# A change to a kernel

A Trainium2 kernel in raw Bass. Each change is traced through the code before it is run; then its result is given, and at the end why.

## The inputs

From the reference program:

~~~python
D_MODEL = 1024
BATCH = 1
SEQ = 256
DEPTH = 2
N_MIXERS = 2
N_A = (DEPTH + 1) // 2
N_B = DEPTH // 2
SSM_EXPAND = 2
D_INNER = SSM_EXPAND * D_MODEL
SSM_HEAD_DIM = 64
SSM_HEADS = D_INNER // SSM_HEAD_DIM
SSM_GROUPS = 8
SSM_HPG = SSM_HEADS // SSM_GROUPS
SSM_STATE = 128
CONV_K = 4
CONV_DIM = D_INNER + 2 * SSM_GROUPS * SSM_STATE
SSM_IN_DIM = D_INNER + CONV_DIM + SSM_HEADS
NORM_GROUP = D_INNER // SSM_GROUPS
CHUNK = 128
DT_MIN = 0.001
DT_MAX = 0.1
MLA_HEADS = 16
Q_LORA = 384
KV_LORA = 256
QK_NOPE = 64
QK_ROPE = 32
V_DIM = 64
QK_DIM = QK_NOPE + QK_ROPE
MLA_IN_DIM = Q_LORA + KV_LORA + QK_ROPE
ROPE_THETA = 10000.0
Q_BLOCK = 128
D_FF = 2816
EPS = 1e-6
DEPTH_2 = 1
CHUNK_2 = 64
MLSTM_HEADS = 4
MLSTM_HD = D_MODEL // MLSTM_HEADS
MLSTM_W = MLSTM_HEADS * MLSTM_HD
DIFF_HEADS = 8
DIFF_HD = D_MODEL // (2 * DIFF_HEADS)
DIFF_W = DIFF_HEADS * 2 * DIFF_HD
RET_HEADS = 4
RET_HD = D_MODEL // RET_HEADS
RET_W = RET_HEADS * RET_HD
N_IN = sum(IN_SIZES)
def setup_inputs(seed=0):
    out = dict(first_inputs(seed))
    for name, value in second_inputs(seed + 1).items():
        if name != "x":
            out[name + "_2"] = value
    return out
def setup_inputs(seed=0):
    import zlib
    import numpy as np
    out = dict(_drawn_inputs(seed))
    spreads = {}
    factors = {'mla_q_a_norm': 6.337,
     'mla_q_norm': 6.525,
     'mla_k_norm': 6.452,
     'diff_lambda_2': 5.429,
     'diff_subln_2': 2.903}
    for name, (base, spread) in spreads.items():
        noise = np.random.default_rng([zlib.crc32(name.encode()), seed]).standard_normal(out[name].shape)
        drawn = base * np.exp(spread * noise) if base else spread * noise
        out[name] = __import__('jax').numpy.asarray(drawn.astype(out[name].dtype))
    for name, factor in factors.items():
        out[name] = (out[name] * factor).astype(out[name].dtype)
    return out
~~~

## The kernel

This version passes the check below. Parts that the changes do not touch are left out, as marked.

~~~python
import math
from contextlib import ExitStack
import numpy as np
import concourse.bass as bass
from concourse import mybir
FP32 = mybir.dt.float32
FP32R = mybir.dt.float32r
I32 = mybir.dt.int32
ALU = mybir.AluOpType
ACT = mybir.ActivationFunctionType
AX = mybir.AxisListType
P = 128
SEQ = 256
NT = SEQ // P
DM = 1024
KD = DM // P
EPS = 1e-6
FF = 2816
FCH = 256
NFF = FF // FCH
SLOTS = 3
BLK = 2048
# ... lines 23 to 26 left out
CONV_K = 4
# ... lines 28 to 44 left out
LINE = 512
# ... lines 46 to 56 left out
class Chain:
    def __init__(self, eng, sem):
        self.eng, self.sem, self.n = eng, sem, 0
    def mark(self, ins):
        ins.then_inc(self.sem, 1)
        self.n += 1
    def wait(self):
        self.eng.wait_ge(self.sem, self.n)
# ... lines 65 to 67 left out
def build(nc, x, positions, norm_w, ffn_w_gate, ffn_w_up, ffn_w_down, ssm_w_in, ssm_conv_w,
# ... lines 69 to 73 left out
    with ctx:
# ... lines 75 to 77 left out
        def sem(name):
            return ctx.enter_context(nc.semaphore(name))
        def sems(prefix, names):
            return {n: sem(f"{prefix}_{n}") for n in names.split()}
# ... lines 82 to 167 left out
        raw = [sb(f"raw{s}", [P, BLK], align=LINE) for s in range(SLOTS)]
        whi = [sb(f"whi{s}", [P, BLK], FP32R, align=LINE) for s in range(SLOTS)]
        wlo = [sb(f"wlo{s}", [P, BLK], FP32R, align=LINE) for s in range(SLOTS)]
        raw_loaded = [sem(f"raw_loaded{s}") for s in range(SLOTS)]
        hi_done, lo_done, block_used = sem("hi_done"), sem("lo_done"), sem("block_used")
        xs_ = sb("x_sb", [P, NT, DM])
        xn = sb("xn", [P, NT, DM])
        XT = sb("XT", [P, KD, 2, SEQ], FP32R, align=LINE)
        aTh = sb("aTh", [P, 2 * SEQ], FP32R, align=LINE)
        aTl = sb("aTl", [P, 2 * SEQ], FP32R, align=LINE)
        XTh, XTl = XT[:, :, 0, :], XT[:, :, 1, :]
        ident = sb("ident", [P, P])
        causal = sb("causal", [P, TRI])
        ident_r = sb("ident_r", [P, P], FP32R)
# ... lines 182 to 190 stand in the diff
                (ssm_norm_w.rearrange("i (c p) -> (i c) p", p=P), 0, 112),
                (ssm_conv_w.rearrange("i k (c p) -> (i k c) p", p=P), 1, 0),
# ... lines 193 to 199 stand in the diff
        psT = PS[:, 6, :]
        psS = PS[:, 7, :]
        flatD = PS[:, 0:4, :].rearrange("p b n -> p (b n)")
        flatG = PS[:, 4:8, :].rearrange("p b n -> p (b n)")
        pe_own, act_own, dve_own, pool_own = (sem(f"{e}_own") for e in ("pe", "act", "dve", "pool"))
        ff_s = sb("ff_s", [P, NT, FCH])
        ff_a = sb("ff_a", [P, NT, FCH])
# ... lines 207 to 210 left out
        stat = sb("stat", [P, NT])
# ... lines 212 to 215 left out
        F_NAMES = "gate_added gate_summed silu_done up_summed a_done ah_done al_done"
        N_NAMES = "sq_done var_done rstd_done half_done diag_done spread_done row_done t_done h_done l_done"
        S_NAMES = "scaled_done h_done l_done"
        F, S_N, S_X = sems("ffn", F_NAMES), sems("norm", N_NAMES), sems("scaled", S_NAMES)
        quarter_done, x_added = sem("quarter_done"), sem("x_added")
# ... lines 221 to 223 left out
        def normed(i, k):
            return S_N["l_done"], KD * i + k + 1
        def scaled(i, k):
            return S_X["l_done"], (KD if i == 6 else 0) + k + 1
        def added(i, q):
            return x_added, 4 * (i - 1) + q + 1
        def load_block(sp, b, n, it=0):
            if n >= SLOTS or not isinstance(it, int):
                sp.wait_ge(lo_done, n + 1 - SLOTS + SLOTS * it)
            for place, src in b.loads:
                sp.dma_start(place(raw[n % SLOTS]), src).then_inc(raw_loaded[n % SLOTS], 16)
        def split_hi(act, n, it=0):
            s, size = n % SLOTS, blocks[n].size
            act.wait_ge(raw_loaded[s], 32 * (n // SLOTS + 1) + 32 * it)
            if n >= SLOTS or not isinstance(it, int):
                act.wait_ge(block_used, n + 1 - SLOTS + SLOTS * it)
            act.activation(whi[s][:, 0:size], raw[s][:, 0:size], ACT.Copy).then_inc(hi_done, 1)
        def split_lo(dve, n, it=0):
            s, size = n % SLOTS, blocks[n].size
            dve.wait_ge(hi_done, n + 1 + SLOTS * it)
            dve.tensor_tensor(wlo[s][:, 0:size], raw[s][:, 0:size], whi[s][:, 0:size].bitcast(FP32),
                              ALU.subtract).then_inc(lo_done, 1)
        def wait_block(pe, n, it=0):
            pe.wait_ge(lo_done, n + 1 + SLOTS * it)
        def wait_high(pe, n, it=0):
            pe.wait_ge(hi_done, n + 1 + SLOTS * it)
# ... lines 250 to 256 left out
        def mul_rows(pe, n, it, k0, nk, width, banks, first, last, Xh=XTh, Xl=XTl, ready=None, part=None):
# ... lines 258 to 272 left out
            if part[-1] == nk - 1:
                m.then_inc(block_used, 1)
            return m
        def mul_out_part(pe, n, lefts, t, k, first, last, bank=lambda t, c: psD[:, 2 * t + c, :], halves=(0, 1)):
# ... lines 277 to 281 left out
        def mul_out(pe, n, it, lefts, first, last, bank=lambda t, c: psD[:, 2 * t + c, :], by_half=None):
            if by_half:
                wait_block(pe, n, it)
                for c in range(2):
# ... lines 286 to 288 left out
                    m.then_inc(*((by_half, 1) if c == 0 else (block_used, 1)))
# ... lines 290 to 303 left out
            m.then_inc(block_used, 1)
            return m
        def last_product(pe, n, lefts, order, norm=None):
            wait_block(pe, n)
            for q, (t, c) in enumerate(order):
# ... lines 309 to 312 left out
                m.then_inc(*((quarter_done, 1) if q < 3 else (block_used, 1)))
# ... lines 314 to 320 left out
        def mul_features(pe, n, bank, it=0):
# ... lines 322 to 330 left out
            m.then_inc(block_used, 1)
            return m
        def high_by_both(pe, o, n, c, k):
            sl = slice(k * 2 * P + c * P, k * 2 * P + (c + 1) * P)
            return pe.matmul(o, whi[n % SLOTS][:, sl], XT[:, k, :, :].rearrange("p a n -> p (a n)"),
                             start=(k == 0), stop=False)
        def low_by_high(pe, o, n, c, k):
            sl = slice(k * 2 * P + c * P, k * 2 * P + (c + 1) * P)
            return pe.matmul(o[:, 0:SEQ], wlo[n % SLOTS][:, sl], XTh[:, k, :], start=False, stop=(k == KD - 1))
        def mul_pairs(pe, n, banks, it=0):
            wait_high(pe, n, it)
            for c in range(2):
                for k in range(KD):
                    high_by_both(pe, banks[:, c, :], n, c, k)
                if c == 0:
                    wait_block(pe, n, it)
                for k in range(KD):
                    m = low_by_high(pe, banks[:, c, :], n, c, k)
            m.then_inc(block_used, 1)
        def mul_first_pairs(pe, n, norm, gate, up):
            first, second = range(KD // 2), range(KD // 2, KD)
            wait_high(pe, n)
            for k in first:
                pe.wait_ge(*normed(norm, k))
                for c in range(2):
                    high_by_both(pe, gate[:, c, :], n, c, k)
            turn_x(pe, norm, 1)
            wait_block(pe, n)
            for c in range(2):
# ... lines 360 to 367 stand in the diff
            for k in second:
                pe.wait_ge(*normed(norm, k))
                for c in range(2):
                    high_by_both(pe, gate[:, c, :], n, c, k)
            for c in range(2):
                for k in second:
                    m = low_by_high(pe, gate[:, c, :], n, c, k)
            m.then_inc(block_used, 1)
            spread_rstd(pe, norm, PS[:, 0, 0:SEQ])
            for c in range(2):
                for k in second:
                    high_by_both(pe, up[:, c, :], n + 1, c, k)
            wait_block(pe, n + 1)
            for c in range(2):
# ... lines 382 to 387 stand in the diff
            for k in range(KD):
                pe.wait_ge(*scaled(norm, k))
                for c in range(2):
                    sl = slice(k * 2 * P + c * P, k * 2 * P + (c + 1) * P)
                    o = banks[:, c, 0:SEQ]
                    pe.matmul(o, whi[s][:, sl], XTh[:, k, :], start=(k == 0), stop=False)
                    pe.matmul(o, whi[s][:, sl], XTl[:, k, :], start=False, stop=False)
            wait_block(pe, n)
            for c in range(2):
                for k in range(KD):
                    sl = slice(k * 2 * P + c * P, k * 2 * P + (c + 1) * P)
                    m = pe.matmul(banks[:, c, 0:SEQ], wlo[s][:, sl], XTh[:, k, :], start=False, stop=(k == KD - 1))
            m.then_inc(block_used, 1)
        def mul_narrow(pe, n, parts):
            s, size = n % SLOTS, blocks[n].size // KD
            wait_block(pe, n)
            for o, c0, width in parts:
                for k in range(KD):
                    sl = slice(k * size + c0, k * size + c0 + width)
                    pe.matmul(o, whi[s][:, sl], XTh[:, k, :], start=(k == 0), stop=False)
                    pe.matmul(o, whi[s][:, sl], XTl[:, k, :], start=False, stop=False)
                    m = pe.matmul(o, wlo[s][:, sl], XTh[:, k, :], start=False, stop=(k == KD - 1))
            m.then_inc(block_used, 1)
        def features(i):
            if i == 0:
                return PS[:, 2:4, 0:SEQ]
            return psD[:, i % 4, :].rearrange("p (c n) -> p c n", c=2)
        def halves(a):
            return [(lambda t, k=k: a[0][:, k * SEQ + t * P:k * SEQ + (t + 1) * P],
                     lambda t, k=k: a[1][:, k * SEQ + t * P:k * SEQ + (t + 1) * P]) for k in range(2)]
        A_T = (aTh, aTl)
# ... lines 419 to 429 stand in the diff
            pe.wait_ge(F["al_done"], f0 + 1)
            mul_out(pe, n0 + 4, 0, halves(A_T), True, False)
            with pe.Fori(1, NFF - 1) as j:
                pe.wait_ge(F["a_done"], f0 + j + 1)
                mul_pairs(pe, n0 + 2, GATE, j)
                mul_pairs(pe, n0 + 3, UP, j)
# ... lines 436 to 439 left out
        def ffn_act(act, i, at, norm):
# ... lines 441 to 443 left out
                act.activation(flat(ff_s), flat(ff_s), ACT.Silu).then_inc(F["silu_done"], 1)
            def left_hi(j, a, free=None):
                if free is not None:
                    act.wait_ge(block_used, free)
                act.wait_ge(F["a_done"], f0 + j + 1)
# ... lines 449 to 454 stand in the diff
            for c in range(1, 3):
                split_hi(act, n0 + 3 + c)
            silu(1)
            with act.Fori(1, NFF - 1) as j:
                split_hi(act, n0 + 3, j)
# ... lines 460 to 465 left out
            hi_upto(act, at, at.n + 1)
        def ffn_dve(dve, i, at, norm):
# ... lines 468 to 470 left out
            def gate_sum(j, gate, ready):
                dve.wait_ge(block_used, ready)
                dve.tensor_reduce(out=ff_s[:, :, :], in_=halves_of(gate), axis=AX.X, op=ALU.add)\
# ... lines 474 to 477 left out
            def gated(j, ready, free=None, up=UP):
                if free is not None:
                    dve.wait_ge(F["al_done"], free)
                dve.wait_ge(block_used, ready)
                dve.tensor_reduce(out=ff_a[:, :, :], in_=halves_of(up), axis=AX.X, op=ALU.add)\
# ... lines 483 to 486 left out
            def left_lo(j, hi, lo):
                dve.wait_ge(F["ah_done"], f0 + j + 1)
                dve.tensor_tensor(lo, flat(ff_a), hi.bitcast(FP32), ALU.subtract).then_inc(F["al_done"], 1)
            lo_upto(dve, at, n0 + 1)
            dve.wait_ge(S_N["row_done"], ROWS_OF_RSTD[norm])
# ... lines 492 to 509 left out
            lo_upto(dve, at, at.n)
        def hi_upto(act, at, n):
            while at.n <= min(n, NB - 1):
                split_hi(act, at.n)
                at.n += 1
        def lo_upto(dve, at, n):
            while at.n <= min(n, NB - 1):
                split_lo(dve, at.n)
                at.n += 1
        diag = ff_a[:, 0, :]
        XT_BANK = [6, 7, 0, 1]
        def x_turned(c):
            return PS[:, XT_BANK[c // 2], (c % 2) * SEQ:(c % 2 + 1) * SEQ]
        def turn_x(pe, i, c):
# ... lines 524 to 531 stand in the diff
                if k % 2:
                    m.then_inc(S_N["t_done"], 1)
        def spread_rstd(pe, i, o):
            pe.wait_ge(S_N["diag_done"], NT * ROWS_OF_RSTD[i])
            pe.matmul(o, ones[:, 0:P], diag, start=True, stop=True).then_inc(S_N["spread_done"], 1)
        def row_act(act, i, o):
            act.wait_ge(S_N["spread_done"], ROWS_OF_RSTD[i])
            act.activation(rstd_row, o, ACT.Copy).then_inc(S_N["row_done"], 1)
        def adds(dve, i, order, used, scale):
            def add(q):
                t, c = order[q]
                dve.wait_ge(*((quarter_done, 3 * (i - 1) + q + 1) if q < 3 else (block_used, used)))
                dve.scalar_tensor_tensor(out=xs_[:, t, c * 512:(c + 1) * 512], in0=psD[:, 2 * t + c, :], scalar=scale(t),
                                         in1=xs_[:, t, c * 512:(c + 1) * 512], op0=ALU.mult, op1=ALU.add)\
                   .then_inc(x_added, 1)
            return add
        def add_ffn(dve, i, ffn):
            dve.wait_ge(S_N["half_done"], i)
            return adds(dve, i, BY_HALF, N[f"ffn{ffn}"] + 3 * NFF, lambda t: rstd_half[:, t:t + 1])
        def norm_act(act, i, col, Xh=XTh):
            S = S_N
            def high(c):
                for k in range(c * KD // 2, (c + 1) * KD // 2):
                    act.wait_ge(S["t_done"], 4 * i + k // 2 + 1)
                    act.activation(Xh[:, k, :], x_turned(k), ACT.Copy, scale=cols[0][:, col + k:col + k + 1])\
# ... lines 557 to 568 stand in the diff
        def rstd_tables(dve, i):
            dve.wait_ge(S_N["rstd_done"], i + 1)
            dve.tensor_scalar(rstd_half[:, :], rstd[:, :], 0.5, None, ALU.mult).then_inc(S_N["half_done"], 1)
            if i in ROWS_OF_RSTD:
                for t in range(NT):
                    dve.tensor_scalar(diag[:, t * P:(t + 1) * P], ident[:, :], rstd[:, t:t + 1], None, ALU.mult)\
                       .then_inc(S_N["diag_done"], 1)
        def x_low(dve, i, col, c, Xh=XTh, Xl=XTl):
            for k in range(c * KD // 2, (c + 1) * KD // 2):
                dve.wait_ge(S_N["h_done"], KD * i + 2 * (k // 2) + 2)
                dve.scalar_tensor_tensor(out=Xl[:, k, :], in0=x_turned(k), scalar=cols[0][:, col + k:col + k + 1],
# ... lines 580 to 591 stand in the diff
            if upto is not None:
                rstd_tables(dve, i)
            x_low(dve, i, col, 1, Xh, Xl)
            if upto is None:
                rstd_tables(dve, i)
        def scaled_x(i, k):
            return zs[:, k // 4, (4 + k % 4) * SEQ:(5 + k % 4) * SEQ] if i == 1 else GT[:, k // 4, k % 4 * SEQ:(k % 4 + 1) * SEQ]
        def scaled_dve(dve, i, col):
            s0 = KD if i == 6 else 0
            dve.wait_ge(S_N["row_done"], ROWS_OF_RSTD[i])
            for c in range(2):
                ks = range(c * KD // 2, (c + 1) * KD // 2)
                for k in ks:
                    dve.scalar_tensor_tensor(out=scaled_x(i, k), in0=x_turned(k),
                                             scalar=cols[0][:, col + k:col + k + 1], in1=rstd_row, op0=ALU.mult, op1=ALU.mult)\
                       .then_inc(S_X["scaled_done"], 1)
                for k in ks:
                    dve.wait_ge(S_X["h_done"], s0 + k + 1)
                    dve.tensor_tensor(XTl[:, k, :], scaled_x(i, k), XTh[:, k, :].bitcast(FP32), ALU.subtract)\
                       .then_inc(S_X["l_done"], 1)
        def scaled_act(act, i):
            s0 = KD if i == 6 else 0
            for k in range(KD):
                act.wait_ge(S_X["scaled_done"], s0 + k + 1)
                act.activation(XTh[:, k, :], scaled_x(i, k), ACT.Copy).then_inc(S_X["h_done"], 1)
        def norm_pool(pool, i):
            pool.wait_ge(S_N["var_done"], i + 1)
            pool.tensor_tensor(rstd[:, :], var[:, :], neghalf[:, 0:NT], ALU.pow).then_inc(S_N["rstd_done"], 1)
        def left_pe(pe, S, src, ready):
            for b in range(4):
# ... lines 622 to 627 left out
                m.then_inc(S["lt"], 1)
        def left_act(act, S, Xh, base=0):
            for b in range(4):
                act.wait_ge(S["lt"], base + b + 1)
                act.activation(Xh[:, 2 * b:2 * b + 2, :], PS[:, 4 + b, :].rearrange("p (k n) -> p k n", k=2), ACT.Copy)\
                   .then_inc(S["lh"], 1)
        def left_dve(dve, S, Xh, Xl, base=0):
            for b in range(4):
                dve.wait_ge(S["lh"], base + b + 1)
                dve.tensor_tensor(Xl[:, 2 * b:2 * b + 2, :], PS[:, 4 + b, :].rearrange("p (k n) -> p k n", k=2),
                                  Xh[:, 2 * b:2 * b + 2, :].bitcast(FP32), ALU.subtract).then_inc(S["ll"], 1)
        def project_pe(pe, S, n, Xh, Xl, base=0, by_tile=None, by_half=None):
            for b in range(4):
                pe.wait_ge(S["ll"], base + b + 1)
# ... lines 642 to 669 left out
        rows = [conv_acc[:, i // 2, i % 2, 0:P] for i in range(3)]
# ... lines 671 to 707 left out
        def ssm_pe(pe):
# ... lines 709 to 715 left out
            pe.wait_ge(S_N["row_done"], ROWS_OF_RSTD[1])
# ... lines 717 to 812 left out
        def conv_act(act, S, i, n, tiles, taps, bias, prev):
            if n is not None:
                act.wait_ge(block_used, n + 1)
                if i >= 2:
                    act.wait_ge(S["silu"], i - 1)
                for c in range(2):
                    m = act.activation(conv_acc[:, i % 2, c, :], features(i)[:, c, :], ACT.Identity,
                                       scale=taps(tiles[c], CONV_K - 1), bias=bias(tiles[c]))
                m.then_inc(S["acc"], 1)
            if prev is not None:
                act.wait_ge(S["tap"], i)
                act.activation(prev, conv_acc[:, (i - 1) % 2, :, :], ACT.Silu).then_inc(S["silu"], 1)
        def conv_dve(dve, own, S, i, tiles, taps):
            dve.wait_ge(S["acc"], i + 1)
            for j in range(CONV_K - 2, -1, -1):
# ... lines 828 to 834 left out
                else:
                    m.then_inc(S["tap"], 1)
        def ssm_taps(ct, j):
            return cols[1][:, j * (XBC // P) + ct:j * (XBC // P) + ct + 1]
        def ssm_act(act, at):
# ... lines 840 to 844 left out
            act.wait_ge(block_used, N["z"] + 2)
# ... lines 846 to 851 left out
            for i in range(NXB + 1):
                hi_upto(act, at, nx + i + 2)
                if i == 1:
                    act.wait_ge(A["xb"], 1)
                    act.activation(hrow[:, H_E, :], hrow[:, H_Q, :], ACT.Exp, scale=-1.0).then_inc(A["e"], 1)
# ... lines 857 to 873 left out
            for g in range(-1, SSM_G):
# ... lines 875 to 886 left out
                if g >= 0:
                    act.wait_ge(A["yz"], g + 1)
                    for t in range(NT):
                        act.activation(sq_junk[:, t, :], zs[:, t, g * 256:(g + 1) * 256], ACT.Square,
                                       accum_out=gss[:, g, t:t + 1]).then_inc(A["sq"], 1)
                k = g + 4
                if k < 8 and k % 2:
                    act.wait_ge(block_used, nz + k + 1)
# ... lines 895 to 897 left out
            for g in range(SSM_G):
                hi_upto(act, at, no + g + 1)
                act.wait_ge(A["gt"], g + 1)
                for c in range(2):
                    k = 2 * g + c
                    act.activation(gTh[:, k, :], psG[:, g % 2, c * SEQ:(c + 1) * SEQ], ACT.Copy,
                                   scale=cols[0][:, 112 + k:113 + k]).then_inc(A["gh"], 1)
            hi_upto(act, at, no + 9)
        def ssm_nat(act, b):
            act.wait_ge(A["turned"], b + 1)
            act.activation(xs_nat[:, :, b * 256:(b + 1) * 256],
                           psG[:, b % 2, :].rearrange("p (t n) -> p t n", t=NT), ACT.Copy).then_inc(A["nat"], 1)
        def ssm_dve(dve, at, own):
# ... lines 911 to 914 left out
            def dt_input():
                dve.wait_ge(A["in"], 48)
                dve.wait_ge(block_used, nd + 1)
# ... lines 918 to 1084 left out
        def mla_pe(pe):
            nq, nk = N["cq"], N["kvr"]
# ... lines 1087 to 1189 left out
        def mla_act(act, at):
            nq, nk = N["cq"], N["kvr"]
# ... lines 1192 to 1194 left out
            for t in range(NT):
                act.activation(cn[:, t, 0:QL], psG[:, t, 0:QL], ACT.Square, scale=rstd[:, t:t + 1],
                               accum_out=mss[:, 0, t:t + 1]).then_inc(M["sq"], 1)
# ... lines 1198 to 1206 left out
            for t in range(NT):
                act.activation(cn[:, t, QL:QL + KVL], PS[:, 6 + t, 0:KVL], ACT.Square, scale=rstd[:, t:t + 1],
                               accum_out=mss[:, 1, t:t + 1]).then_inc(M["sq"], 1)
                act.activation(krot[:, t, :], PS[:, 6 + t, KVL:RW], ACT.Square, scale=rstd[:, t:t + 1],
                               accum_out=mss[:, 2, t:t + 1]).then_inc(M["sq"], 1)
# ... lines 1212 to 1266 left out
        def mla_dve(dve, at, own):
            nq, nk = N["cq"], N["kvr"]
# ... lines 1269 to 1367 left out
            for h in range(MH + 2):
                if h < MH:
# ... lines 1370 to 1372 left out
                    for t, sl in enumerate((slice(0, P), slice(P, TRI))):
                        m = dve.tensor_tensor_reduce(out=sS[:, h % 2, sl], in0=psG[:, scores_bank(h), sl], in1=notyet[:, sl],
                                                     scale=1.0, scalar=-3.0e38, op0=ALU.add, op1=ALU.max,
                                                     accum_out=mx[:, h % 2, t:t + 1])
# ... lines 1377 to 1403 left out
        def mla_pool(pool, own):
            half = neghalf[:, 0:1]
# ... lines 1406 to 1479 left out
        def b2_pe(pe):
            pe_n = N["if"]
            mul_first_rows(pe, N["mv"], 6, [psG[:, t, :] for t in range(NT)], 512, HTh, HTl, PS[:, 2, 0:SEQ])
            pe.wait_ge(S_N["row_done"], ROWS_OF_RSTD[6])
# ... lines 1484 to 1602 left out
        def values_act(act, at, n, dst):
            for c in range(2):
                hi_upto(act, at, n + 2 * c + 3)
                act.wait_ge(block_used, n + 2 * c + 2)
# ... lines 1607 to 1609 left out
        def gate_act(act, at, n, c, func, free):
            hi_upto(act, at, n + 2 * c + 3)
            act.wait_ge(block_used, n + 2 * c + 2)
# ... lines 1613 to 1615 left out
        def squares_act(act, i, width, banks):
            act.wait_ge(B["o"], i + 1)
            for t in range(NT):
                act.activation(ff_s[:, t, 0:width], banks[t], ACT.Square, accum_out=oss[:, i, t:t + 1]).then_inc(B["sq"], 1)
# ... lines 1620 to 1624 left out
        def features_dve(dve, at, n):
            for i in range(8):
                lo_upto(dve, at, n + i + 2)
                dve.wait_ge(block_used, n + i + 1)
                dve.tensor_reduce(out=QK[:, 2 * i:2 * i + 2, :], in_=pair_banks(i).rearrange("p c (h n) -> p c n h", h=2),
                                  axis=AX.X, op=ALU.add).then_inc(B["fcp"], 1)
        def b2_act(act, at):
# ... lines 1632 to 1636 left out
            act.wait_ge(block_used, N["mv"] + 2)
            for t in range(NT):
                m = act.activation(Vh[:, t, 0:2, 0:LD], psG[:, t, :].rearrange("p (h n) -> p h n", h=2), ACT.Copy,
                                   scale=rstd[:, t:t + 1])
# ... lines 1641 to 1643 left out
            for i in range(9):
                hi_upto(act, at, n + i + 2)
                if i == 1:
                    act.wait_ge(B["x0"], 1)
                    act.activation(grow[:, G_E, :], grow[:, G_Q, :], ACT.Exp, scale=-1.0).then_inc(B["e"], 1)
# ... lines 1649 to 1651 left out
                if i == 6:
                    act.wait_ge(B["gr"], 1)
                    act.activation(grow[:, G_LN, :], grow[:, G_Q, :], ACT.Exp, scale=-1.0).then_inc(B["e"], 1)
# ... lines 1655 to 1659 left out
            act.wait_ge(block_used, N["mv_rest"] + 2)
            act.activation(Vh[:, :, 2:4, 0:LD], PS[:, 0:2, :].rearrange("p t (h n) -> p t h n", h=2), ACT.Copy)\
               .then_inc(B["cp"], 1)
            for h in range(LH):
                hi_upto(act, at, N["mo"] + h + 2)
                act.wait_ge(B["seg"], h + 1)
                act.activation(gate_w[:, :], gate_w[:, :], ACT.Exp, scale=-1.0).then_inc(B["w"], 1)
# ... lines 1667 to 1675 left out
            for h in range(DH + 1):
                if h < DH:
                    act.wait_ge(B["nm"], h + 1)
                    for t, sl in enumerate((slice(0, P), slice(P, TRI))):
                        for c in range(2):
                            act.activation(U[:, h % 2, c, sl], U[:, h % 2, c, sl], ACT.Exp, scale=DHD ** -0.5,
                                           bias=dnm[:, h % 2, t, c:c + 1],
                                           accum_out=dsum[:, h % 2, t, c:c + 1]).then_inc(B["de"], 1)
                hi_upto(act, at, N["gd"] + min(h // 2, 3) + 2)
                if h >= 1:
# ... lines 1686 to 1689 left out
                    act.activation(AWT[:, :], psT[:, 0:TRI], ACT.Copy).then_inc(B["atc"], 1)
# ... lines 1691 to 1697 left out
            for h in range(LH):
                act.wait_ge(B["rtab"], 1)
                act.activation(rdec[:, h, :], gate_w[:, :], ACT.Exp,
                               scale=math.log(1.0 - 2.0 ** (-5.0 - h))).then_inc(B["rtab"], 1)
# ... lines 1702 to 1715 left out
        def post_act(act, i, used, scale=lambda t: 1.0):
            for q, (t, c) in enumerate(BY_TILE):
                act.wait_ge(*((quarter_done, 3 * (i - 1) + q + 1) if q < 3 else (block_used, used)))
                act.activation(Y[:, t, c * 512:(c + 1) * 512], psD[:, 2 * t + c, :], ACT.Square, scale=scale(t),
                               accum_out=zss[:, t, c:c + 1]).then_inc(B["zsq"], 1)
        def post_dve(dve, own, i, gain_ready, scale=None):
            def add(q):
                t, h = BY_TILE[q]
                if h == 0:
                    dve.wait_ge(*gain_ready)
                    for c in range(2):
                        dve.wait_ge(B["zsq"], 4 * i + 2 * t + c + 1)
                        own.mark(dve.tensor_scalar(zvar[:, t, c:c + 1], zss[:, t, c:c + 1], 1.0 / DM, EPS / 2,
                                                   ALU.mult, ALU.add))
                        if c:
                            own.wait()
                            dve.tensor_tensor(var[:, t:t + 1], zvar[:, t, 0:1], zvar[:, t, 1:2], ALU.add)\
                               .then_inc(B["zvar"], 1)
                        m = dve.tensor_tensor(xn[:, t, c * 512:(c + 1) * 512], psD[:, 2 * t + c, :],
                                              gain_row[:, c * 512:(c + 1) * 512], ALU.mult)
                    own.link(m)
                    dve.wait_ge(B["zr"], NT * i + t + 1)
                    if scale is not None:
                        own.link(dve.tensor_tensor(post_rstd[:, t:t + 1], post_rstd[:, t:t + 1], scale(t), ALU.mult))
                sl = slice(h * 512, (h + 1) * 512)
                dve.scalar_tensor_tensor(out=xs_[:, t, sl], in0=xn[:, t, sl], scalar=post_rstd[:, t:t + 1],
                                         in1=xs_[:, t, sl], op0=ALU.mult, op1=ALU.add).then_inc(x_added, 1)
# ... lines 1743 to 1759 left out
        def gate_out_dve(dve, first):
            for c in range(2):
                dve.wait_ge(B["gev"], first + c)
                dve.tensor_tensor(xn[:, :, c * 512:(c + 1) * 512], xn[:, :, c * 512:(c + 1) * 512],
                                  GT[:, :, c * 512:(c + 1) * 512], ALU.mult).then_inc(B["hs"], 1)
        def b2_dve(dve, at, own):
# ... lines 1766 to 1778 left out
            def gate_input():
                dve.wait_ge(block_used, N["if"] + 1)
# ... lines 1781 to 1854 left out
            dve.wait_ge(block_used, N["mlstm_out"] + 4)
# ... lines 1856 to 1939 left out
            for c, done in enumerate(((B["half"], 1), (block_used, N["ret_out"] + 4))):
                dve.wait_ge(*done)
# ... lines 1942 to 1948 left out
        def add_gated(dve, own, used, gev):
            dve.wait_ge(block_used, used)
# ... lines 1951 to 1982 left out
        def _(sp):
            def stream(lo, hi):
                for n in range(lo, hi):
                    load_block(sp, blocks[n], n)
            def ffn_stream(i):
                wg, wu, wd = FFN_W[i]
                n0, cu = N[f"ffn{i}"], (FF if i == 4 else 0)
                with sp.Fori(0, NFF - 2) as j:
                    load_block(sp, rows_block(wu, 0, KD, j * FCH + (cu + FCH), FCH), n0 + 3, j)
# ... lines 1992 to 2003 stand in the diff
            sp.dma_start(posi[:, :], positions.rearrange("b (t p) -> p (b t)", p=P)).then_inc(M["in"], 16)
            sp.dma_start(qn_row[:, :], mla_q_norm[0:1, :].to_broadcast([P, DQ])).then_inc(M["in"], 16)
            sp.dma_start(kn_row[:, :], mla_k_norm[0:1, :].to_broadcast([P, DQ])).then_inc(M["in"], 16)
            sp.dma_start(k_gain[:, :], mla_k_norm[0:1, 0:DN].rearrange("i d -> d i")).then_inc(M["in"], 16)
            sp.wait_ge(M["gain1"], 1)
            sp.dma_start(q_gain[0:DN, :], mla_q_norm[0:1, 0:DN].rearrange("i d -> d i")).then_inc(M["in"], 16)
            ffn_stream(0)
            stream(N["z"], N["ssm_out"] + 8)
            stream(N["ffn1"], N["ffn1"] + 3)
            ffn_stream(1)
            stream(N["ffn2"], N["ffn2"] + 3)
            ffn_stream(2)
            stream(N["cq"], N["mla_out"] + 4)
            stream(N["ffn3"], N["ffn3"] + 3)
            ffn_stream(3)
            sp.wait_ge(*added(5, 3))
            for dst, src in ((gain_row[:, :], norm_gains_2[0, 1:2, :].to_broadcast([P, DM])),
# ... lines 2021 to 2025 left out
                sp.dma_start(dst, src).then_inc(B["in"], 16)
            stream(N["mv"], N["ffn4"] + 2)
            sp.wait_ge(*added(7, 3))
            sp.dma_start(gain_row[:, :], norm_gains_2[0, 3:4, :].to_broadcast([P, DM])).then_inc(B["in"], 16)
            stream(N["ffn4"] + 2, N["ffn4"] + 3)
            ffn_stream(4)
            for q, (t, c) in enumerate(BY_TILE):
                sl = slice(c * 512, (c + 1) * 512)
                sp.wait_ge(*added(8, q))
                sp.dma_start(out[0, t * P:(t + 1) * P, sl], xs_[:, t, sl]).then_inc(s_out, 16)
            sp.wait_ge(s_out, 64)
        @block.gpsimd
        def _(pool):
            own = Chain(pool, pool_own)
            own.mark(pool.memset(ident[:, :], 0.0))
            own.mark(pool.memset(causal[:, :], 1.0))
            pool.memset(neghalf[:, :], -0.5)
            pool.memset(ones[:, :], 1.0).then_inc(s_const, 1)
            own.wait()
            pool.affine_select(out=ident[:, :], in_=ident[:, :], compare_op=ALU.not_equal, fill=1.0,
                               base=0, pattern=[[-1, P]], channel_multiplier=1).then_inc(s_const, 1)
            for c in (0, 2 * P):
                pool.affine_select(out=causal[:, c:c + P], in_=causal[:, c:c + P], compare_op=ALU.is_ge,
                                   fill=0.0, base=0, pattern=[[1, P]], channel_multiplier=-1).then_inc(s_const, 1)
# ... lines 2050 to 2056 left out
            mla_pool(pool, own)
            norm_pool(pool, 5)
            norm_pool(pool, 6)
            b2_pool(pool, own)
            norm_pool(pool, 7)
            post_pool(pool, 1)
# ... lines 2063 to 2074 stand in the diff
            ssm_act(act, at)
            norm_act(act, 2, 16)
            ffn_act(act, 1, at, 2)
            norm_act(act, 3, 24)
            ffn_act(act, 2, at, 3)
            norm_act(act, 4, 32)
            mla_act(act, at)
            norm_act(act, 5, 40)
            ffn_act(act, 3, at, 5)
            norm_act(act, 6, 48, HTh)
            b2_act(act, at)
            norm_act(act, 7, 64)
            ffn_act(act, 4, at, 7)
            post_act(act, 8, NB, lambda t: rstd[:, t:t + 1])
        @block.vector
# ... lines 2090 to 2098 stand in the diff
            dve.tensor_scalar(masked[:, :], causal[:, 0:SEQ], -1.0, 2.0 ** 100, ALU.add, ALU.mult).then_inc(A["masked"], 1)
            ffn_dve(dve, 0, at, 0)
            norm_dve(dve, 1, 8, add_ffn(dve, 1, 0), at, N["z"] + 1, X1h, X1l)
            ssm_dve(dve, at, own)
            norm_dve(dve, 2, 16, adds(dve, 2, BY_HALF, N["ssm_out"] + 8, lambda t: 1.0))
            ffn_dve(dve, 1, at, 2)
            norm_dve(dve, 3, 24, add_ffn(dve, 3, 1))
            ffn_dve(dve, 2, at, 3)
            norm_dve(dve, 4, 32, add_ffn(dve, 4, 2), at, N["cq"] + 1)
            mla_dve(dve, at, own)
            norm_dve(dve, 5, 40, adds(dve, 5, BY_HALF, N["mla_out"] + 4, lambda t: 1.0))
            ffn_dve(dve, 3, at, 5)
            norm_dve(dve, 6, 48, add_ffn(dve, 6, 3), at, N["mv"] + 1, HTh, HTl)
            b2_dve(dve, at, own)
            norm_dve(dve, 7, 64, post_dve(dve, own, 0, (B["in"], 80)))
            ffn_dve(dve, 4, at, 7)
            post = post_dve(dve, own, 1, (B["in"], 96), lambda t: rstd[:, t:t + 1])
            for q in range(4):
                post(q)
        @block.tensor
# ... lines 2119 to 2130 stand in the diff
            ffn_pe(pe, 2, 3, 4)
            mla_pe(pe)
            ffn_pe(pe, 3, 5, 6)
            b2_pe(pe)
            ffn_pe(pe, 4, 7, None)
_INS = ['x', 'positions', 'norm_w', 'ffn_w_gate', 'ffn_w_up', 'ffn_w_down', 'ssm_w_in', 'ssm_conv_w',
# ... lines 2137 to 2152 left out
~~~

## The check

Each version is built for the chip and then run in the instruction-level simulator with its race detector on. The run must end, and the outputs must be finite and agree with the reference within bounds. A version can fail by a data race, a semaphore race, a deadlock, NaN or inf, wrong values, a read of memory that it has not written, or a refusal by the build. The simulator fills memory that was never written with NaN and refuses most reads of bytes that still belong to an earlier tile.

## Change 1, to the kernel above

~~~diff
--- before.py
+++ after.py
@@ -182,9 +182,10 @@
         neghalf = sb("neghalf", [P, 16])
         ones = sb("ones", [P, SEQ])
         cols = [sb(f"cols{i}", [P, P]) for i in range(3)]
-        x_in = [sem(f"x_in{t}") for t in range(NT)]
-        s_rows, s_rowt, s_rowc, s_const, s_out = (
-            sem(n) for n in "rows_in rows_turned cols_done consts gout".split())
+        x_in = [sem(f"x_half_in{c}") for c in range(2)]
+        s_gain, s_rows, s_rowt, s_rowc, s_const, s_out = (
+            sem(n) for n in "gains_in rows_in rows_turned cols_done consts gout".split())
+        half_in, half_hi, half_lo = sem("half_block_in"), sem("half_block_hi"), sem("half_block_lo")
         NROW = [(norm_w.rearrange("i m (c p) -> (i m c) p", p=P), 0, 0),
                 (norm_gains_2.rearrange("i m (c p) -> (i m c) p", p=P), 0, 48),
                 (ssm_conv_b.rearrange("i (c p) -> (i c) p", p=P), 0, 80),
@@ -193,7 +194,7 @@
                 (mlstm_conv_2.rearrange("i k (c p) -> (i k c) p", p=P), 2, 0),
                 (mla_q_a_norm.rearrange("i (c p) -> (i c) p", p=P), 2, 64),
                 (mla_kv_a_norm.rearrange("i (c p) -> (i c) p", p=P), 2, 67)]
-        ROWS_IN = [P, P, 69]
+        ROWS_IN, COLS_AT = [P, P, 69], [48, 0, 0]
         PS = ctx.enter_context(nc.psum_tensor("PS", [P, 8, 512], FP32))
         psD = PS[:, 0:4, :]
         psG = PS[:, 4:6, :]
@@ -360,8 +361,7 @@
                 for k in first:
                     low_by_high(pe, gate[:, c, :], n, c, k)
             wait_high(pe, n + 1)
-            if norm:
-                pe.wait_ge(*added(norm, 3))
+            pe.wait_ge(*added(norm, 3))
             for c in range(2):
                 for k in first:
                     high_by_both(pe, up[:, c, :], n + 1, c, k)
@@ -382,6 +382,42 @@
                 for k in range(KD):
                     m = low_by_high(pe, up[:, c, :], n + 1, c, k)
             m.then_inc(block_used, 1)
+        def mul_start_pairs(pe, gate, up):
+            first, second = range(KD // 2), range(KD // 2, KD)
+            pe.wait_ge(half_hi, 1)
+            for k in first:
+                pe.wait_ge(*normed(0, k))
+                for c in range(2):
+                    high_by_both(pe, gate[:, c, :], 0, c, k)
+            turn_x(pe, 0, 1)
+            pe.wait_ge(half_lo, 1)
+            for c in range(2):
+                for k in first:
+                    low_by_high(pe, gate[:, c, :], 0, c, k)
+            wait_high(pe, 0)
+            for k in second:
+                pe.wait_ge(*normed(0, k))
+                for c in range(2):
+                    high_by_both(pe, gate[:, c, :], 0, c, k)
+            wait_block(pe, 0)
+            for c in range(2):
+                for k in second:
+                    m = low_by_high(pe, gate[:, c, :], 0, c, k)
+            m.then_inc(block_used, 1)
+            spread_rstd(pe, 0, PS[:, 0, 0:SEQ])
+            pe.wait_ge(s_rows, 16 * (len(NROW) - 1))
+            for i in range(3):
+                pe.transpose(ROWS_AT[i], rows[i][0:ROWS_IN[i], :], ident[0:ROWS_IN[i], 0:ROWS_IN[i]]).then_inc(s_rowt, 1)
+            wait_high(pe, 1)
+            for c in range(2):
+                for k in range(KD):
+                    high_by_both(pe, up[:, c, :], 1, c, k)
+            wait_block(pe, 1)
+            for c in range(2):
+                for k in range(KD):
+                    m = low_by_high(pe, up[:, c, :], 1, c, k)
+            m.then_inc(block_used, 1)
+            pe.wait_ge(s_rowc, 4)
         def mul_first_features(pe, n, norm, banks=PS[:, 2:4, :]):
             s = n % SLOTS
             wait_high(pe, n)
@@ -419,11 +455,15 @@
         A_LAST = (last_hi[:, :], last_lo[:, :])
         def flat(a):
             return a[:, :, :].rearrange("p c n -> p (c n)")
+        ROWS_AT = [PS[:, 7, i * P:i * P + ROWS_IN[i]] for i in range(3)]
         GATE, UP = PS[:, 6:8, :], PS[:, 4:6, :]
         UP0 = PS[:, 2:4, :]
         def ffn_pe(pe, i, norm, after):
             n0, f0 = N[f"ffn{i}"], NFF * i
-            mul_first_pairs(pe, n0, norm, UP, UP0)
+            if norm:
+                mul_first_pairs(pe, n0, norm, UP, UP0)
+            else:
+                mul_start_pairs(pe, UP, UP0)
             mul_pairs(pe, n0 + 2, GATE)
             pe.wait_ge(F["gate_added"], f0 + 1)
             mul_pairs(pe, n0 + 3, UP)
@@ -449,6 +489,11 @@
                 act.activation(a, flat(ff_a), ACT.Copy).then_inc(F["ah_done"], 1)
             hi_upto(act, at, n0 + 2)
             row_act(act, norm, PS[:, 0, 0:SEQ])
+            if norm == 0:
+                act.wait_ge(s_rowt, 4)
+                for r in range(3):
+                    act.activation(cols[r][:, COLS_AT[r]:ROWS_IN[r]], ROWS_AT[r][:, COLS_AT[r]:], ACT.Copy)\
+                       .then_inc(s_rowc, 1)
             silu(0)
             split_hi(act, n0 + 3)
             left_hi(0, aTh[:, :])
@@ -524,8 +569,7 @@
             if i:
                 pe.wait_ge(*added(i, (1 if c == 0 else 3) if i < 7 else 2 + c))
             else:
-                for t in range(NT):
-                    pe.wait_ge(x_in[t], 16)
+                pe.wait_ge(x_in[c], 16 * NT)
             for k in range(c * KD // 2, (c + 1) * KD // 2):
                 for t in range(NT):
                     m = pe.transpose(x_turned(k)[:, t * P:(t + 1) * P], xs_[:, t, k * P:(k + 1) * P], ident[:, :])
@@ -557,12 +601,39 @@
                        .then_inc(S["h_done"], 1)
             high(0)
             for t in range(NT):
-                if i == 0:
-                    act.wait_ge(x_in[t], 16)
-                else:
-                    act.wait_ge(*added(i, 2 + t if i < 7 else 1 + 2 * t))
+                act.wait_ge(*added(i, 2 + t if i < 7 else 1 + 2 * t))
                 act.activation(xn[:, t, :], xs_[:, t, :], ACT.Square, accum_out=stat[:, t:t + 1]).then_inc(S["sq_done"], 1)
             high(1)
+        def start_act(act, at):
+            S, half = S_N, BLK // 2
+            def high(ks):
+                for k in ks:
+                    act.wait_ge(S["t_done"], k // 2 + 1)
+                    act.activation(XTh[:, k, :], x_turned(k), ACT.Copy, scale=cols[0][:, k:k + 1]).then_inc(S["h_done"], 1)
+            high(range(KD // 2))
+            act.wait_ge(half_in, 16)
+            act.activation(whi[0][:, 0:half], raw[0][:, 0:half], ACT.Copy).then_inc(half_hi, 1)
+            act.wait_ge(x_in[0], 16 * NT)
+            act.wait_ge(x_in[1], 16 * NT)
+            for t in range(NT):
+                act.activation(xn[:, t, :], xs_[:, t, :], ACT.Square, accum_out=stat[:, t:t + 1]).then_inc(S["sq_done"], 1)
+            act.wait_ge(raw_loaded[0], 32)
+            act.activation(whi[0][:, half:BLK], raw[0][:, half:BLK], ACT.Copy).then_inc(hi_done, 1)
+            high(range(KD // 2, KD))
+            at.n = 1
+        def start_dve(dve, at):
+            half = BLK // 2
+            x_low(dve, 0, 0, 0)
+            dve.wait_ge(half_hi, 1)
+            dve.tensor_tensor(wlo[0][:, 0:half], raw[0][:, 0:half], whi[0][:, 0:half].bitcast(FP32),
+                              ALU.subtract).then_inc(half_lo, 1)
+            variance(dve, 0)
+            dve.wait_ge(hi_done, 1)
+            dve.tensor_tensor(wlo[0][:, half:BLK], raw[0][:, half:BLK], whi[0][:, half:BLK].bitcast(FP32),
+                              ALU.subtract).then_inc(lo_done, 1)
+            x_low(dve, 0, 0, 1)
+            rstd_tables(dve, 0)
+            at.n = 1
         def variance(dve, i):
             dve.wait_ge(S_N["sq_done"], NT * (i + 1))
             dve.tensor_scalar(var[:, :], stat[:, :], 1.0 / DM, EPS, ALU.mult, ALU.add).then_inc(S_N["var_done"], 1)
@@ -580,12 +651,10 @@
                                          in1=Xh[:, k, :].bitcast(FP32), op0=ALU.mult, op1=ALU.subtract)\
                    .then_inc(S_N["l_done"], 1)
         def norm_dve(dve, i, col, add, at=None, upto=None, Xh=XTh, Xl=XTl):
-            if i:
-                for q in range(3):
-                    add(q)
+            for q in range(3):
+                add(q)
             x_low(dve, i, col, 0, Xh, Xl)
-            if i:
-                add(3)
+            add(3)
             if upto is not None:
                 lo_upto(dve, at, upto)
             variance(dve, i)
@@ -1992,12 +2061,23 @@
                     load_block(sp, down_block(wd, j), n0 + 4, j)
                     load_block(sp, rows_block(wg, 0, KD, j * FCH + 2 * FCH, FCH), n0 + 5, j)
                 stream(n0 + 3 * NFF - 3, n0 + 3 * NFF)
-            for t in range(NT):
-                sp.dma_start(xs_[:, t, :], x[0, t * P:(t + 1) * P, :]).then_inc(x_in[t], 16)
-            stream(0, 1)
-            for src, r, at in NROW:
+            def x_half(c):
+                for t in range(NT):
+                    sp.dma_start(xs_[:, t, c * 512:(c + 1) * 512], x[0, t * P:(t + 1) * P, c * 512:(c + 1) * 512])\
+                      .then_inc(x_in[c], 16)
+            def first_block(k, nk, done):
+                v = ffn_w_gate[0, 0].rearrange("(c p) n -> p c n", p=P)
+                sp.dma_start(raw[0][:, k * FCH:(k + nk) * FCH].rearrange("p (k n) -> p k n", n=FCH),
+                             v[:, k:k + nk, 0:FCH]).then_inc(done, 16)
+            x_half(0)
+            first_block(0, 4, half_in)
+            x_half(1)
+            first_block(4, 2, raw_loaded[0])
+            first_block(6, 2, raw_loaded[0])
+            stream(1, 2)
+            for src, r, at in NROW[1:]:
                 sp.dma_start(rows[r][at:at + src.shape[0], :], src).then_inc(s_rows, 16)
-            stream(1, 3)
+            stream(2, 3)
             sp.dma_start(dtb[:, :], ssm_dt_bias.rearrange("i h -> h i")).then_inc(A["in"], 16)
             sp.dma_start(alog[:, :], ssm_a_log.rearrange("i h -> h i")).then_inc(A["in"], 16)
             sp.dma_start(dskip[:, :], ssm_d[0:1, :].to_broadcast([P, SSM_HEADS])).then_inc(A["in"], 16)
@@ -2063,12 +2143,11 @@
         @block.scalar
         def _(act):
             at, own = Position(), Chain(act, act_own)
-            hi_upto(act, at, 0)
-            for i in range(3):
-                act.wait_ge(s_rowt, i + 1)
-                act.activation(cols[i][:, 0:ROWS_IN[i]], PS[:, 2 + i, 0:ROWS_IN[i]], ACT.Copy).then_inc(s_rowc, 1)
-            act.wait_ge(s_rowc, 3)
-            norm_act(act, 0, 0)
+            act.dma_start(rows[0][0:48, :], NROW[0][0]).then_inc(s_gain, 16)
+            act.wait_ge(s_rowt, 1)
+            act.activation(cols[0][:, 0:48], PS[:, 2, 0:48], ACT.Copy).then_inc(s_rowc, 1)
+            act.wait_ge(s_rowc, 1)
+            start_act(act, at)
             hi_upto(act, at, 2)
             ffn_act(act, 0, at, 0)
             norm_act(act, 1, 8, X1h)
@@ -2090,9 +2169,8 @@
         def _(dve):
             at, own = Position(), Chain(dve, dve_own)
             dve.wait_ge(s_const, 4)
-            lo_upto(dve, at, 0)
-            dve.wait_ge(s_rowc, 3)
-            norm_dve(dve, 0, 0, None)
+            dve.wait_ge(s_rowc, 1)
+            start_dve(dve, at)
             dve.tensor_copy(ident_r[:, :], ident[:, :])
             dve.tensor_tensor(pick[:, :], ident[0:2 * SSM_HEADS, 0:SSM_HEADS],
                               ident[0:2 * SSM_HEADS, SSM_HEADS:2 * SSM_HEADS], ALU.add)
@@ -2119,12 +2197,10 @@
         def _(pe):
             own = Chain(pe, pe_own)
             pe.wait_ge(s_const, 4)
+            pe.wait_ge(s_gain, 16)
+            pe.transpose(PS[:, 2, 0:48], rows[0][0:48, :], ident[0:48, 0:48]).then_inc(s_rowt, 1)
             turn_x(pe, 0, 0)
-            pe.wait_ge(s_rows, 16 * len(NROW))
-            for i in range(3):
-                pe.transpose(PS[:, 2 + i, 0:ROWS_IN[i]], rows[i][0:ROWS_IN[i], :], ident[0:ROWS_IN[i], 0:ROWS_IN[i]])\
-                  .then_inc(s_rowt, 1)
-            pe.wait_ge(s_rowc, 3)
+            pe.wait_ge(s_rowc, 1)
             ffn_pe(pe, 0, 0, 1)
             ssm_pe(pe)
             ffn_pe(pe, 1, 2, 3)
~~~

### Trace

1. Hunks in order.
- Setup: `x_in` becomes two column-half semaphores; `s_gain`, `half_in`, `half_hi` and `half_lo` are new. `COLS_AT = [48, 0, 0]` is new.
- `mul_first_pairs`: the `if norm` guard goes.
- `mul_start_pairs`: new PE body for blocks 0 and 1 (`gate` banks 4-5, `up` banks 2-3), with three row transposes inside.
- `ROWS_AT`: bank 7, columns from 0, 128 and 256. `ffn_pe` picks the start body for norm 0.
- `ffn_act`: for norm 0, three copies into `cols`.
- `turn_x`: waits for one half of x.
- `norm_act`/`norm_dve`: lose the `i == 0` case; `start_act`/`start_dve` are new.
- SP stream: x by halves, block 0 in three DMAs, `NROW[1:]` later.
- Engine heads: `rows[0][0:48]` is loaded from the ACT queue and transposed first into bank 2. `s_rowc` is awaited at 1.

2. The gain load. `act.dma_start(rows[0][0:48, :], NROW[0][0]).then_inc(s_gain, 16)` is followed on PE by `pe.wait_ge(s_gain, 16)` and the transpose into `PS[:, 2, 0:48]`. The next table entry starts at row 48, so entry 0 fills rows 0 to 47. `ident` is covered by `s_const` 4: ones 1, ident 1, causal 2. ACT waits `s_rowt` 1, writes `cols[0][:, 0:48]`, raises `s_rowc` to 1 and waits on it itself; DVE waits for the same value. Norm 0 reads columns 0 to 7, so every early reader has an ordered writer.

3. Can another increment satisfy `s_rowc >= 1`? The other three come from ACT after `s_rowt` 4, and PE raises `s_rowt` past 1 only after its own `pe.wait_ge(s_rowc, 1)`. All four come from ACT in order, so value 1 means the gain copy. `s_rowt` likewise has only PE as its source: 1, then 2 to 4.

4. x by halves. `x_half(c)` posts two DMAs of 16 on `x_in[c]`, total 32; `turn_x` waits `16 * NT` = 32. Chunks k=0..3 read columns 0-511 and k=4..7 read 512-1023, matching c. The squares read full rows and ACT waits for both semaphores first. The full sum is awaited, which meets the Trainium skill's DMA page: only the full count says that all the data landed.

5. Block 0. `first_block(0, 4, half_in)` fills `raw[0][:, 0:1024]`; the next two fill 1024:1536 and 1536:2048, each adding 16 to `raw_loaded[0]`, so `raw_loaded[0]` is 32. Block 3 in slot 0 expects 32*(1+1)=64, consistent with two loads per block. The layout is k*256+c*128, which equals `sl = k * 2 * P + c * P`. The definition of block 0's original loads is left out; its use as `gate` with norm 0 fits `ffn_w_gate[0, 0]`, columns 0 to 255.

6. Splits. ACT raises `half_hi` to 1 for 0:1024 and `hi_done` to 1 for 1024:2048. DVE raises `half_lo` and then `lo_done` to 1. Both set `at.n = 1`, so `hi_upto(act, at, 2)` splits blocks 1 and 2, and `lo_upto(dve, at, n0 + 1)` splits block 1. Does reloading slot 0 overtake a reader? Block 3's load waits `lo_done` 1, raised by DVE after the second half; the first half is earlier on DVE, a strict-FIFO queue by the Trainium skill's PSUM page, and both DVE halves waited on ACT's halves. Rewriting `whi[0]` waits `block_used` 1, raised at the last block-0 matmul; matmuls complete in program order. No early overwrite appears.

7. PE walk. `half_hi` 1; for k=0..3, `normed(0, k)` = `l_done` k+1, two matmuls to banks 4 and 5 with start at k=0. Then `turn_x(pe, 0, 1)` fills banks 0 and 1, `half_lo`, low products k=0..3, `wait_high(0)`, k=4..7, `wait_block(0)`, low products to k=7, where stop is set, and `block_used` 1. `up` covers all eight k for each bank and gives `block_used` 2. Counts match the old pair body.

8. Is there a cycle? DVE `x_low(0)` needs `h_done` 4, from ACT after `t_done` 2, from `turn_x(0, 0)`. DVE then needs `half_hi`, and `variance` needs `sq_done` 2, which ACT gives with no PE wait beyond `t_done` 2. `hi_done` 1 needs only DMA. ACT's second `high` needs `t_done` 4, behind PE's `l_done` 4 and `half_hi`, both earlier. DVE gives `lo_done` 1 before `x_low(1)`, and `rstd_tables` follows, giving `diag_done` 2 for `spread_rstd`. ACT's `row_act` comes after blocks 1 and 2 are split, which need only DMA. The row transposes wait `s_rows` from independent SP DMAs; ACT then waits `s_rowt` 4 and raises `s_rowc` to 4; PE waits for it after `up`. `up` needs `hi_done` 2 and `lo_done` 2, neither behind `s_rowc` 4. The graph closes without a cycle.

9. PSUM banks. Bank 0 for the spread row held k=4 and 5; PE has passed `l_done` 8, raised after ACT and DVE read them. Bank 7 held k=2 and 3; `l_done` 4 covers both readers, because each DVE read waited for that pair's `h_done`. The three transposes occupy columns 0-127, 128-255 and 256-324, inside 512. ACT reads only after `s_rowt` 4, while PE moves to banks 2 and 3. Bank 2's gain read was closed by `s_rowc` 1. `GATE`, banks 6-7, is written next by `mul_pairs(pe, n0 + 2, GATE)`; could it meet ACT's row reads in bank 7? `pe.wait_ge(s_rowc, 4)` stands immediately before it. This is closed.

10. Late tables. ACT copies `cols[0][:, 48:128]`, `cols[1][:, 0:128]` and `cols[2][:, 0:69]`; the slices have widths 80, 128 and 69 on both sides. `ROWS_AT[0]` columns 0:48 are not recopied, so readers of the gain columns are not disturbed. DVE no longer waits for `s_rowc` 3: is a later `ssm_taps` read unordered? PE passes `s_rowc` 4 before its later `block_used` increments; `conv_act` waits `block_used, n + 1`, and `conv_dve` waits `acc` from ACT. Both are behind the copies through PE.

11. `rows` lies in `conv_acc`, now read later, during ffn0. `conv_act` overwrites it first in `ssm_act`, after ACT has waited `s_rowt` 4. In `rows[0]`, SP writes rows from 48 up while PE reads 0:48, so the bytes are disjoint. `s_rows` counts `len(NROW) - 1` DMAs of 16, matching `NROW[1:]`. Whether `conv_acc` shares bytes with a buffer written in ffn0 stands in left-out allocation lines; the printed `ff_s`, `ff_a`, `xn`, `aTh` and `XT` are allocated under their own names.

12. Removed cases. `norm_act` and `norm_dve` are called only with i from 1; `mul_first_pairs` only with non-zero norms, so `added(norm, 3)` is at least 4 and reachable as before. Four more semaphores are a small growth; the total cannot be formed.

13. Weighing: no fault was found on any printed line. The riskiest new access is the reuse of bank 7 for the row transposes next to `GATE`, closed by `normed(0, k)` before and `pe.wait_ge(s_rowc, 4)` after. The remaining doubt is unseen aliasing of `conv_acc`. The forecast is that the version passes.

Verdict before the run: it passes the check (chance of passing: 84 in 100).

### Result

The version passed the check. It also gave the right result on a Trainium2 chip.

## Why change 1 passed

A near version failed with a data race:

~~~text
PsumBankConflict: PSUM bank conflict (core 0): Activation READ(PS) and the earlier PE WRITE(PS) both use PSUM bank 7, partitions 0-31, and nothing orders them: the earlier instruction is PE instruction #53 and engine Activation is only synchronized with PE instructions through #51.
Prior Instruction I-4767 :  PE Matmult out=[dt.float32@PS_set+3840:[[4096, 128], [1, 69]]] in=[dt.float32@ident_set:[[128, 69], [1, 69]], dt.float32@conv_acc_set+512:[[1024, 69], [1, 128]]] start_tensor_calc=True stop_tensor_calc=True is_transpose=True tile_size=(128, 128) tile_position=(0, 0)  update:S[rows_turned]++1
[cut]
~~~

From that version to this one:

~~~diff
--- before.py
+++ after.py
@@ -491,6 +491,6 @@
             row_act(act, norm, PS[:, 0, 0:SEQ])
             if norm == 0:
+                act.wait_ge(s_rowt, 4)
                 for r in range(3):
-                    act.wait_ge(s_rowt, r + 2)
                     act.activation(cols[r][:, COLS_AT[r]:ROWS_IN[r]], ROWS_AT[r][:, COLS_AT[r]:], ACT.Copy)\
                        .then_inc(s_rowc, 1)
~~~

The place most easily broken is bank 7. `ROWS_AT` puts all three row transposes into it, at columns 0, 128 and 256, and ACT then copies each out. The columns are disjoint, but the Trainium skill's PSUM page says two engines on the same bank and quadrant at once collide, whatever the columns. ACT must therefore not read the first result while PE may still write the second or third.

The line that keeps this right is `act.wait_ge(s_rowt, 4)` ahead of the loop. One increment is the gain transpose and three are the row transposes, so 4 means PE has finished all of them.

The near version waited `r + 2` inside the loop, so its first copy started at 2. Its message names an ACT read and PE instruction #53 in bank 7, with ACT synchronized only through #51. The output offset 3840 is 7*512 + 256 and its width is 69: the third transpose. The first copy, at `r = 0`, is the likely reader, since its wait covers only the first row transpose.

On the far side `pe.wait_ge(s_rowc, 4)` holds PE until all three copies are done, before `mul_pairs(pe, n0 + 2, GATE)` writes banks 6 and 7.

The trace in hindsight. The forecast was right. Step 9 decided it: "ACT reads only after `s_rowt` 4" is the line whose loss gave the race. Step 13 credits bank 7 to `normed(0, k)` and `pe.wait_ge(s_rowc, 4)`, which guard the bank before and after; the middle guard, `s_rowt` 4, is tied to bank 7 only in step 9, where the shared-bank rule is not spelled out. Recounted: `s_rowt` reaches 1 + 3 = 4, `s_rowc` 1 + 3 = 4, `x_in[c]` 32, `raw_loaded[0]` 32. Step 8's `diag_done` 2 and step 11's aliasing and `ssm_act` order rest partly on left-out lines. The pass shows no fault from these in the simulator, and the chip run gave the right result.

To carry over. When several PE results are packed into one PSUM bank and quadrant, check that the reading engine's first wait covers the last write that PE makes there without waiting for the reader, not only the write of the columns it reads.
